# A change to a kernel

A Trainium2 kernel in Tile. Each change is traced through the code before it is run; then its result is given, and at the end why.

## The inputs

From the reference program:

~~~python
D_MODEL = 1024
BATCH = 1
SEQ = 512
DEPTH = 2
CHUNK = 64
EPS = 1e-6
ROPE_THETA = 10000.0
N_BRANCH = 3
GM_GROUPS = 4
GM_GROUP_DIM = 128
GM_WIDTH = GM_GROUPS * GM_GROUP_DIM
GM_BLOCK = 128
ATT_HEADS = 4
ATT_HEAD_DIM = 128
ATT_WIDTH = ATT_HEADS * ATT_HEAD_DIM
IDX_HEADS = 8
IDX_DIM = 64
TOPK_MAX = 256
Q_BLOCK = 128
LRU_BLOCKS = 8
LRU_BLOCK_DIM = 64
LRU_WIDTH = LRU_BLOCKS * LRU_BLOCK_DIM
LRU_CONV = 4
LRU_C = 8.0
FFN_DIM = 2816
FFN_CONV = 3
IN_SIZES = (GM_WIDTH, GM_WIDTH, ATT_WIDTH, ATT_WIDTH, ATT_WIDTH,
            IDX_HEADS * IDX_DIM, IDX_DIM, IDX_HEADS, LRU_WIDTH, LRU_WIDTH)
IN_SPLITS = tuple(int(v) for v in np.cumsum(IN_SIZES)[:-1])
D_IN = int(sum(IN_SIZES))
BRANCH_WIDTH = 512
kernel_name = 'hybrid_gmlp_dsa_rglru_convffn_block'
_first_inputs = setup_inputs
_narrow_inputs = setup_inputs
~~~

The reference program's inputs, by name, type and shape:

~~~text
x: float32 [1, 512, 1024]
c: float32 [1, 1024]
w_mod: float32 [2, 1024, 6144]
b_mod: float32 [2, 6144]
g_pre1: float32 [2, 1024]
g_post1: float32 [2, 1024]
w_in: float32 [2, 1024, 4168]
gm_v_g: float32 [2, 512]
gm_w_s: float32 [2, 4, 128, 128]
gm_b_s: float32 [2, 4, 128]
lru_conv_w: float32 [2, 4, 512]
lru_conv_b: float32 [2, 512]
lru_w_r: float32 [2, 8, 64, 64]
lru_b_r: float32 [2, 512]
lru_w_i: float32 [2, 8, 64, 64]
lru_b_i: float32 [2, 512]
lru_lam: float32 [2, 512]
w_branch: float32 [2, 3, 512, 1024]
w_gate: float32 [2, 1024, 3072]
b_gate: float32 [2, 3072]
w_o: float32 [2, 1024, 1024]
g_pre2: float32 [2, 1024]
g_post2: float32 [2, 1024]
ffn_w_up: float32 [2, 1024, 5632]
ffn_conv_w: float32 [2, 3, 5632]
ffn_conv_b: float32 [2, 5632]
ffn_w_down: float32 [2, 2816, 1024]
~~~

## The kernel

This version passes the check below. Parts that the changes do not touch are left out, as marked.

~~~python
from contextlib import ExitStack
import numpy as np
import concourse.bass as bass
import concourse.tile as tile
from concourse import mybir
from concourse._compat import with_exitstack
F32 = mybir.dt.float32
F32R = mybir.dt.float32r
I32 = mybir.dt.int32
AF = mybir.ActivationFunctionType
ALU = mybir.AluOpType
AX = mybir.AxisListType
P = 128
D = 1024
KT = D // P
SEQ = 512
TB = SEQ // P
DEPTH = 2
FFN = 2816
FT = FFN // P
EPS = 1e-6
# ... lines 22 to 32 stand in the diff
    n += [("lg", j) for j in range(4)]
    n += [("gv", t) for t in range(4)] + [("gu", j) for j in range(4)]
    def branch(b):
        r = []
        for p in range(4):
            r += [("gate", b, 2 * p), ("gate", b, 2 * p + 1), ("br", b, p)]
        return r
    n += branch(2)
    n += [("v", t) for t in range(4)]
    for j in range(4):
        n += [("k", j), ("q", j)]
    n += branch(0) + branch(1)
    n += [("wo", k) for k in range(KT)]
    for j in range(FT):
        n += [("up", j), ("up", FT + j)]
    n += [("dn", k) for k in range(FT)]
    return n
UNITS = unit_names()
NU = len(UNITS)
@with_exitstack
def trunk_kernel(ctx: ExitStack, tc: tile.TileContext, x, cc, wm, wu, cp, rows, gmw, gmb, lruw, cst, out):
# ... lines 54 to 63 stand in the diff
    pp = ctx.enter_context(tc.tile_pool(name="pp", bufs=8, space=bass.MemoryType.PSUM))
    dp = ctx.enter_context(tc.tile_pool(name="dp", bufs=1, space=bass.MemoryType.DRAM))
    ctx.enter_context(tc.manual_schedule())
    V, A_, G_, T_ = nc.vector, nc.scalar, nc.gpsimd, nc.tensor
    cnt = [0]
    def nm(s):
        cnt[0] += 1
        return f"{s}_{cnt[0]}"
# ... lines 72 to 78 stand in the diff
        if acc is None:
            A_.activation(o, i, f, bias=bias, scale=scale)
        else:
            A_.activation(o, i, f, bias=bias, scale=scale, accum_out=acc)
    def copy(o, i, scale=1.0):
        A_.activation(o, i, AF.Copy, scale=scale)
    def tt(o, a, b, op, eng=None):
        (eng or V).tensor_tensor(o, a, b, op)
    def ts(o, a, s1, s2, op0, op1=None, eng=None):
        if op1 is None:
            (eng or V).tensor_scalar(o, a, s1, None, op0=op0)
        else:
            (eng or V).tensor_scalar(o, a, s1, s2, op0=op0, op1=op1)
    def stt(o, a, s, b, op0, op1):
        V.scalar_tensor_tensor(o, a, s, b, op0=op0, op1=op1)
    M, AD, SU = ALU.mult, ALU.add, ALU.subtract
    def mm(o, l, r, start, stop):
        T_.matmul(o, l, r, start=start, stop=stop)
    def mm3(o, l, r, start, stop):
        (lh, ll), (rh, rl) = l, r
        T_.matmul(o, lh, rh, start=start, stop=False)
        T_.matmul(o, ll, rh, start=False, stop=False)
        T_.matmul(o, lh, rl, start=False, stop=stop)
# ... lines 102 to 109 left out
    class Stream:
# ... lines 111 to 117 left out
        def dma(self, upto):
            while self.nd < min(upto, DEPTH * NU):
                t = wp.tile([P, 1024], F32, tag="wst", name=nm("wst"), bufs=NST)
# ... lines 121 to 124 left out
        def conv(self, upto):
            lim = (self.cur if self.hold is None else self.hold) + RB
            while self.ncv < min(upto, lim, DEPTH * NU):
                self.dma(self.ncv + 1)
                t = self.st.pop(self.ncv)
                h = wp.tile([P, 1024], F32R, tag="wh", name=nm("wh"), bufs=RB)
                lo = wp.tile([P, 1024], F32R, tag="wl", name=nm("wl"), bufs=RB)
                copy(h, t)
                tt(lo, t, h.bitcast(F32), SU)
# ... lines 134 to 136 left out
        def extra(self, n):
            for _ in range(n):
                self.dma(self.ncv + 1)
                t = self.st.pop(self.ncv)
                hs, ls = [], []
                for i in range(2):
                    h, lo = S(F32R), S(F32R)
                    sl = slice(i * 512, (i + 1) * 512)
                    copy(h, t[:, sl])
                    tt(lo, t[:, sl], h.bitcast(F32), SU, G_)
                    hs.append(h)
                    ls.append(lo)
                self.w[self.ncv] = Weight(hs, ls)
                self.ncv += 1
                self.dma(self.ncv + 4)
        def get(self, kind):
            assert UNITS[self.cur % NU][0] == kind, (UNITS[self.cur % NU], kind)
            self.conv(self.cur + 1 + LA)
            w = self.w.pop(self.cur)
            self.cur += 1
            return w
    W = Stream()
# ... lines 159 to 170 stand in the diff
                    except StopIteration:
                        self.tasks.remove(t)
                        break
                    if c < 0:
                        t[1] = self.slot - c
# ... lines 176 to 191 stand in the diff
        G_.tensor_tensor(y, h, mhalf, ALU.pow)
        return y
    ks = one.tile([P, NCST], F32, name="ks")
    nc.sync.dma_start(ks[:, :K_CA], cst[:, :K_CA])
    ident = ks[:, K_ID:K_ID + P]
    ones = ks[:, K_ONE:K_ONE + P]
    cos_a, sin_a = ks[:, K_CA:K_CA + 512], ks[:, K_SA:K_SA + 512]
    cos_i, sin_i = ks[:, K_CI:K_CI + 512], ks[:, K_SI:K_SI + 512]
    craw = one.tile([P, KT], F32, name="craw")
# ... lines 201 to 210 stand in the diff
    xd = dp.tile([TB, P, D], F32, name="xd")
    mod = {}
    def row(t, r, half):
        src = rows[r, half * 512:(half + 1) * 512]
        nc.sync.dma_start(t, bass.AP(tensor=src.tensor, offset=src.offset, ap=[[0, P], [1, 512]]))
    def mod_row(l, v, acc, hf, o):
        kind = v % 3
        sl = slice(hf * 512, (hf + 1) * 512)
        b = S()
        row(b, l * 10 + v, hf)
        g = None
        if kind:
            g = S()
            row(g, l * 10 + 6 + (v // 3) * 2 + (kind - 1), hf)
        p = bank()
        mm(p, ones, acc[:, sl], True, True)
        if kind == 0:
            tt(o[:, sl], p, b, AD)
        else:
            if kind == 1:
                stt(b, p, 1.0, b, AD, AD)
            else:
                tt(b, p, b, AD)
            tt(o[:, sl], b, g, M, G_)
    def mod_acc(acc, t, k):
        if k == 0:
            ts(acc, t, cact[:, 0:1], None, M)
        else:
            stt(acc, t, cact[:, k:k + 1], acc, M, AD)
    def mod_task(l, v, key):
        st = {}
        def load(k):
# ... lines 243 to 263 stand in the diff
        hT[0] = one.tile([P, KT, 512], F32R, tag="hh", name=nm("hh"))
        hT[1] = one.tile([P, KT, 512], F32R, tag="hl", name=nm("hl"))
    def sumsq(srcs):
# ... lines 267 to 277 stand in the diff
            t = S()
            sl = slice(hf * 512, (hf + 1) * 512)
            stt(t, xs[hf], y, mod["A", s][:, sl], M, M)
            tt(t, t, mod["B", s][:, sl], AD, G_)
            xa.append(t)
        return xa
    def norm_out(tb, xa):
        for hf in range(2):
            p = bank([P, 4, P])
            for i in range(4):
                T_.transpose(p[:, i, :], xa[hf][:, i * P:(i + 1) * P], ident)
            oh = hT[0][:, hf * 4:hf * 4 + 4, tb * P:(tb + 1) * P]
            ol = hT[1][:, hf * 4:hf * 4 + 4, tb * P:(tb + 1) * P]
            copy(oh, p)
            tt(ol, p, oh.bitcast(F32), SU)
    def hs(k, c0, n):
        return hT[0][:, k, c0:c0 + n], hT[1][:, k, c0:c0 + n]
    def cm(ps, w, c0=0, n=512):
        for k in range(KT):
            mm3(ps[:, c0:c0 + n], w(k * P, P), hs(k, c0, n), k == 0, k == KT - 1)
    carry = []
    def start_halves(kind, n):
        us = []
        for _ in range(n):
            w = W.get(kind)
            p = bank()
            cm(p, w, 0, 256)
            us.append((w, p))
        return us
    def finish_halves(us):
        for w, p in us:
            cm(p, w, 256, 256)
            carry.append(p)
    def col(kind, budget=2.0):
        if carry:
            p = carry.pop(0)
            return p
        p = bank()
        w = W.get(kind)
        cm(p, w)
        return p
    def split(o_h, o_l, src, eng=None):
        copy(o_h, src)
        tt(o_l, src, o_h.bitcast(F32), SU, eng)
    def tok_phase(kind, nk, hl_of, xs, g, s, nxt, store=None):
        ps = [[bank() for _ in range(2)] for _ in range(TB)]
        for k in range(nk - TAIL):
            a = hl_of(k)
            w = W.get(kind)
            for tb in range(TB):
                tsl = slice(tb * P, (tb + 1) * P)
                for hf in range(2):
                    mm3(ps[tb][hf], (a[0][:, tsl], a[1][:, tsl]), w(hf * 512, 512), k == 0, False)
        W.hold = W.cur
        ws = [(hl_of(k), W.get(kind)) for k in range(nk - TAIL, nk)]
        if nxt:
            W.conv(W.cur + 1)
# ... lines 335 to 343 stand in the diff
            og[tb] = []
            for hf in range(2):
                t = S()
                tt(t, ps[tb][hf], g[:, hf * 512:(hf + 1) * 512], M)
                og[tb].append(t)
            y1[tb] = sumsq(ps[tb])
        def s2(tb):
            for hf in range(2):
                stt(xs[tb][hf], og[tb][hf], y1[tb], xs[tb][hf], M, AD)
                if store is not None:
                    nc.sync.dma_start(store[tb, :, hf * 512:(hf + 1) * 512], xs[tb][hf])
            del og[tb]
            if nxt:
                y2[tb] = sumsq(xs[tb])
        def s3(tb):
            xa[tb] = norm_in(xs[tb], y2[tb], s)
# ... lines 360 to 377 stand in the diff
        r = S()
        copy(r[0:64], p[64:128])
        copy(r[64:128], p[0:64])
        d = S()
        tt(d, p, cs, M)
# ... lines 383 to 399 stand in the diff
                    ts(acc[:, :n], acc[:, :n], w, None, M)
                else:
                    stt(acc[:, :n], r[:, :n], w, acc[:, :n], M, AD)
                if h % 2:
                    yield 1.2
# ... lines 405 to 410 stand in the diff
            cur = sc
            for it in range(TOPK // 8):
                m = m8[:, it * 8:it * 8 + 8]
                V.max(m, cur[:, :n])
                if it < TOPK // 8 - 1:
                    V.match_replace(wk[:, :n], m, cur[:, :n], -3.0e38)
                cur = wk
# ... lines 418 to 437 stand in the diff
            for wi_, ob, lst in ((0, O_BR, rr), (1, O_BI, ii)):
                p = bank()
                mm(p, wts[wi_][:, t * P:(t + 1) * P], xc[t], True, True)
# ... lines 441 to 460 stand in the diff
            yield 1.2
            V.tensor_tensor_scan(xc[t], aa[t], ii[t], 0.0, M, AD)
            yield 0.6
        while len(gl) < 4:
            yield -1
        for t in range(4):
            tt(xc[t], xc[t], gl[t], M)
            yh, yl = S(F32R), S(F32R)
            split(yh, yl, xc[t], G_)
# ... lines 470 to 476 stand in the diff
        tt(na, na, lam, ALU.min)
        e = small(4)
        act(e, na, AF.Exp)
        z = small(4)
        V.tensor_scalar(z, e, 2.0, None, op0=AD)
        V.reciprocal(z, z)
        tt(z, z, e, M)
        z2 = small(4)
        tt(z2, z, z, M)
        s = small(4)
        V.memset(s, 2.0 / 17)
# ... lines 488 to 501 stand in the diff
        mv = small(2)
        V.bn_aggr(mv, st)
        h = small(1)
        V.tensor_scalar(h, mv[:, 1:2], EPS, None, op0=AD)
        y = rsqrt(h)
        ts(g, g, mv[:, 0:1], y, SU, M)
    def gmlp_mix(lw, vh, u, ws, bs, res):
        for o in vh:
            ln_tok(o)
            yield 1.2
        while len(u) < 4:
            yield -1
        yield -2
        for g in range(4):
            p = bank([P, 4, P])
            for n in range(4):
                mm(p[:, n, :], vh[n][:, g * P:(g + 1) * P], ws[:, g * P:(g + 1) * P], True, True)
            t = S(shape=[P, 4, P])
            bb = bs[:, g * P:(g + 1) * P][:, None, :].to_broadcast([P, 4, P])
# ... lines 521 to 531 stand in the diff
            n = P * (i + 1)
            q, k = qk[hd]
            p = bank()
            mm(p[:, :n], q[:, i * P:(i + 1) * P], k[:, :n], True, True)
            s = S()
            mx = small(1)
            V.tensor_tensor_reduce(s[:, :n], p[:, :n], bias[i][:, :n], P ** -0.5, -3.0e38, AD, ALU.max, mx)
            nmx = small(1)
            V.tensor_scalar(nmx, mx, -1.0, None, op0=M)
            sm = small(1)
            act(s[:, :n], s[:, :n], AF.Exp, bias=nmx, acc=sm)
            r = small(1)
            V.reciprocal(r, sm)
            ts(s[:, :n], s[:, :n], r, None, M, eng=G_)
            st[hd, i] = s
            if i == TB - 1:
                qk[hd] = None
        def flip(hd, i):
            s = st.pop((hd, i))
            n = P * (i + 1)
            pt = bank()
            for kb in range(i + 1):
                T_.transpose(pt[:, kb * P:(kb + 1) * P], s[:, kb * P:(kb + 1) * P], ident)
            sT = S()
            copy(sT[:, :n], pt[:, :n])
            st[hd, i] = sT
        def values(hd, i):
            sT = st.pop((hd, i))
            if i == 0:
                o[hd] = bank()
            for kb in range(i + 1):
                mm(o[hd][:, i * P:(i + 1) * P], v[kb][:, hd * P:(hd + 1) * P], sT[:, kb * P:(kb + 1) * P],
                   kb == 0, kb == i)
            if i == TB - 1:
                yh, yl = S(F32R), S(F32R)
                p = o.pop(hd)
                copy(yh, p)
                tt(yl, p, yh.bitcast(F32), SU)
# ... lines 570 to 580 stand in the diff
                values(*pairs[n - 3])
            yield 1.0
            yield -1
# ... lines 584 to 599 stand in the diff
        xc = []
        for t in range(4):
            p = col("lx")
            o = S()
            c = lambda tap: lw[:, O_CW + tap * 4 + t:O_CW + tap * 4 + t + 1]
            act(o, p, AF.Identity, bias=lw[:, O_CB + t:O_CB + t + 1], scale=c(3))
            for d in (1, 2, 3):
                stt(o[:, d:], p[:, :512 - d], c(3 - d), o[:, d:], M, AD)
# ... lines 608 to 637 stand in the diff
            act(o, p, AF.Gelu_apprx_tanh)
            gl.append(o)
            B.pump(3.0)
        ws, bs = S(), S()
        nc.sync.dma_start(ws, gmw[l])
        V.memset(ws[64:128].rearrange("p (g t) -> p g t", g=4)[:, :, 0:64], 0.0)
        srcb = gmb[l]
        nc.sync.dma_start(bs, bass.AP(tensor=srcb.tensor, offset=srcb.offset, ap=[[0, P], [1, 512]]))
        def tok_units(kind):
            ps = [bank() for _ in range(TB)]
            for t in range(4):
                w = W.get(kind)
                for tb in range(TB):
                    for i in range(2):
                        k = 2 * t + i
                        mm3(ps[tb], hs(k, tb * P, P), w(i * 512, 512), k == 0, k == KT - 1)
                if t < 3:
                    B.pump(3.0)
            return ps
        vh = []
        for p in tok_units("gv"):
            o = S()
            act(o, p, AF.Gelu_apprx_tanh)
            vh.append(o)
        u, ya = [], []
        mix = gmlp_mix(lw, vh, u, ws, bs, ya)
        B.add(mix, True)
        for t in range(4):
            p = col("gu")
            o = S()
            act(o, p, AF.Gelu_apprx_tanh)
# ... lines 669 to 675 stand in the diff
            for pr in range(4):
                th = []
                for j in (2 * pr, 2 * pr + 1):
                    p = col("gate")
                    t = S()
                    act(t, p, AF.Tanh, bias=bg2[:, b * 8 + j:b * 8 + j + 1], scale=0.5)
                    th.append(t)
                    B.pump(budget)
                if callable(ys):
                    ys = ys()
                w = W.get("br")
                for i in range(2):
                    j = 2 * pr + i
                    p = bank()
                    for k in range(4):
                        mm3(p, w((i * 4 + k) * P, P), ys[k], k == 0, k == 3)
                    if first:
                        m[j] = S()
                        stt(m[j], th[i], 1.0, p, AD, M)
                    else:
                        stt(th[i], th[i], 1.0, p, AD, M)
                        tt(m[j], m[j], th[i], AD, None if last else G_)
                    if last:
                        a, c = S(F32R), S(F32R)
                        copy(a, m[j], 0.5)
                        stt(c, m[j], 0.5, a.bitcast(F32), M, SU)
                        mh[j] = (a, c)
                        m[j] = None
                B.pump(budget)
        def get_yc():
            while len(yc) < 4:
                B.pump(10.0)
            return yc
        branch(2, get_yc, True, False, 2.5)
        del yc[:]
        v = []
        for p in tok_units("v"):
            o = S()
# ... lines 714 to 728 stand in the diff
            B.drain()
            return yb
        branch(1, get_yb, False, True, 2.5)
        B.drain()
        xs = []
        for tb in range(TB):
            xs.append([S(), S()])
            src = x if l == 0 else xd
            for hf in range(2):
# ... lines 738 to 747 stand in the diff
            c = lambda tap: lw[:, O_FW + tap * 44 + j:O_FW + tap * 44 + j + 1]
            act(o, p, AF.Identity, bias=lw[:, O_FB + j:O_FB + j + 1], scale=c(2))
# ... lines 750 to 764 stand in the diff
            aj[k] = None
# ... lines 766 to 812 stand in the diff
        hf, c = divmod(k * P, 512)
        for tb in range(TB):
            T_.transpose(p[:, tb, :], xs0[tb][hf][:, c:c + P], ident)
# ... lines 816 to 833 stand in the diff
    w_o, up, dn = a["w_o"], a["ffn_w_up"], a["ffn_w_down"]
    wu = np.zeros((DEPTH, NU, P, 1024), f)
    def tile_of(w):
        return w.reshape(KT, P, P).transpose(1, 0, 2).reshape(P, 1024)
    def pair_of(w):
        return w.reshape(2, P, 512).transpose(1, 0, 2).reshape(P, 1024)
    for l in range(DEPTH):
        wi = w_in[l]
        for i, u in enumerate(UNITS):
            k, j = u[0], u[1]
            if k in ("lx", "lg", "gu", "q", "k"):
                c0 = {"lx": C_LX, "lg": C_LG, "gu": 0, "q": C_Q, "k": C_K}[k] + j * P
                wu[l, i] = tile_of(wi[:, c0:c0 + P])
            elif k == "qi":
# ... lines 848 to 855 stand in the diff
                wu[l, i] = pair_of(wi[j * 256:(j + 1) * 256, c0:c0 + 512])
            elif k == "gate":
                c0 = j * D + u[2] * P
                wu[l, i] = tile_of(w_gate[l][:, c0:c0 + P])
            elif k == "br":
                w = w_br[l, j][:, u[2] * 256:(u[2] + 1) * 256].reshape(4, P, 2, P)
                wu[l, i] = w.transpose(1, 2, 0, 3).reshape(P, 1024)
            elif k == "wo":
                wu[l, i] = w_o[l][j * P:(j + 1) * P]
            elif k == "up":
                wu[l, i] = tile_of(up[l][:, j * P:(j + 1) * P])
            elif k == "dn":
                wu[l, i] = dn[l][j * P:(j + 1) * P]
    cp = np.zeros((DEPTH, P, NCOL), f)
    def cols(v):
        return v.reshape(-1, P).T
    for l in range(DEPTH):
        c = cp[l]
        c[:, O_CW:O_CW + 16] = cols(a["lru_conv_w"][l])
        c[:, O_CB:O_CB + 4] = cols(a["lru_conv_b"][l])
        c[:, O_BR:O_BR + 4] = cols(a["lru_b_r"][l])
        c[:, O_BI:O_BI + 4] = cols(a["lru_b_i"][l])
        c[:, O_LAM:O_LAM + 4] = cols(a["lru_lam"][l])
        c[:, O_GV:O_GV + 4] = cols(a["gm_v_g"][l])
# ... lines 880 to 886 stand in the diff
        rows[l * 10:l * 10 + 6] = a["b_mod"][l].reshape(6, D)
        for i, n in enumerate(("g_pre1", "g_post1", "g_pre2", "g_post2")):
            rows[l * 10 + 6 + i] = a[n][l]
    gmw = a["gm_w_s"].transpose(0, 3, 1, 2).reshape(DEPTH, P, 512)
    gmb = a["gm_b_s"].reshape(DEPTH, 512)
    lruw = np.zeros((DEPTH, 2, P, 4, P), f)
    for i, n in enumerate(("lru_w_r", "lru_w_i")):
        w = a[n].reshape(DEPTH, 4, 2, 64, 64)
        for e in range(2):
            lruw[:, i, e * 64:(e + 1) * 64, :, e * 64:(e + 1) * 64] = w[:, :, e].transpose(0, 2, 1, 3)
    lruw = lruw.reshape(DEPTH, 2, P, 512)
    k = np.zeros((P, NCST), f)
    k[:, K_ID:K_ID + P] = np.eye(P, dtype=f)
# ... lines 900 to 906 stand in the diff
        cs, sn = np.cos(ang).astype(f), np.sin(ang).astype(f)
        k[:, oc:oc + SEQ] = cs.T[idx]
        k[:, os_:os_ + SEQ] = sn.T[idx] * np.where(p < 64, f(-1), f(1))[:, None]
    return {
        "x": a["x"].reshape(TB, P, D),
        "c": a["c"].reshape(KT, P).T,
        "wm": a["w_mod"],
        "wu": wu, "cp": cp, "rows": rows, "gmw": gmw, "gmb": gmb, "lruw": lruw, "cst": k,
    }
_INS = ["x", "c", "wm", "wu", "cp", "rows", "gmw", "gmb", "lruw", "cst"]
def kernel(**inputs):
    import concourse.bacc as bacc
    from concourse.bass_utils import run_bass_kernel_spmd
    laid = lay_out({n: np.asarray(v) for n, v in inputs.items()})
    nc = bacc.Bacc("TRN2", target_bir_lowering=False, num_devices=1)
    arrays, args = {}, []
    for n in _INS:
        a = np.ascontiguousarray(laid[n])
        arrays[f"in_{n}_dram"] = a
        args.append(nc.dram_tensor(f"in_{n}_dram", a.shape, mybir.dt.from_np(a.dtype), kind="ExternalInput").ap())
    args.append(nc.dram_tensor("out_0_dram", (TB, P, D), F32, kind="ExternalOutput").ap())
# ... lines 928 to 930 left out
    return r.results[0]["out_0_dram"].reshape(1, SEQ, D)
~~~

## The check

Each version is built for the chip and then run in the instruction-level simulator with its race detector on. The run must end, and the outputs must be finite and agree with the reference within bounds. A version can fail by a data race, a semaphore race, a deadlock, NaN or inf, wrong values, a read of memory that it has not written, or a refusal by the build. The simulator fills memory that was never written with NaN and refuses most reads of bytes that still belong to an earlier tile. Tile gives a tile its slot at its first write; tiles of one tag take their slots in the order in which the code first writes them, while other ready work may be reordered; a deadlock over slots is found when the kernel is built. The race detector takes semaphore waits and drains, with what follows from them, as order. Queue order serves between TensorE's matmuls and transposes, except in the row-tile case below; on another engine it does not order a compute instruction's write after an earlier compute instruction's read, whatever the distance. It also counts as data races, when nothing orders them, two engines on one PSUM bank and 32-partition quadrant, reads included; two matmuls from different row tiles of one tiling mode into one bank and quadrant; and two Pool instructions in which different Q7 cores both read or both write the same 16 partitions, the cores being counted from each operand's start partition. A wait on an engine's compute instruction covers its earlier compute instructions. Most reads of SBUF or PSUM bytes last written under another tensor's name are refused, padding included.

## Change 1, to the kernel above

~~~diff
--- before.py
+++ after.py
@@ -22,11 +22,11 @@
 NEG = -1.0e30
 TOPK = 128
 C_Q, C_K, C_V, C_QI, C_KI, C_WI, C_LX, C_LG = 1024, 1536, 2048, 2560, 3072, 3136, 3144, 3656
-O_CW, O_CB, O_BR, O_BI, O_LAM, O_GV, O_BG, O_FW, O_FB, O_WI, O_SH = (
-    0, 16, 20, 24, 28, 32, 36, 60, 192, 236, 300)
-NCOL = 316
-K_ID, K_ONE, K_M, K_CA, K_SA, K_CI, K_SI = 0, 128, 256, 258, 770, 1282, 1794
-NCST = 2306
+O_CW, O_CB, O_BR, O_BI, O_LAM, O_GV, O_BG, O_FW, O_FB, O_SH = (
+    0, 16, 20, 24, 28, 32, 36, 60, 192, 236)
+NCOL = 244
+K_ID, K_ONE, K_M, K_CA, K_SA, K_CI, K_SI = 0, 128, 256, 257, 769, 1281, 1793
+NCST = 2305
 def unit_names():
     n = [("lx", j) for j in range(4)]
     n += [("qi", j) for j in range(4)] + [("ki", 0)]
@@ -54,10 +54,10 @@
     nc = tc.nc
     RB = 5
     LA = 3
-    NS = 39
+    NS = 38
     NST = 6
     TAIL = 4
-    NHALF = 3
+    NHALF = 4
     one = ctx.enter_context(tc.tile_pool(name="one", bufs=1))
     wp = ctx.enter_context(tc.tile_pool(name="wp", bufs=1))
     sp = ctx.enter_context(tc.tile_pool(name="sp", bufs=1))
@@ -72,7 +72,7 @@
     def S(dt=F32, shape=None):
         return sp.tile(shape or [P, 512], dt, tag="S", name=nm("s"), bufs=NS)
     def small(w=8, dt=F32):
-        return sp.tile([P, w], dt, tag="sm", name=nm("sm"), bufs=40)
+        return sp.tile([P, w], dt, tag="sm", name=nm("sm"), bufs=32)
     def bank(shape=None):
         return pp.tile(shape or [P, 512], F32, tag="ps", name=nm("ps"))
     def act(o, i, f, bias=0.0, scale=1.0, acc=None):
@@ -159,12 +159,19 @@
     class Bg:
         def __init__(self):
             self.tasks = []
+            self.low = []
+            self.every = 1
             self.slot = 0
         def add(self, gen, first=False):
             self.tasks.insert(0 if first else len(self.tasks), [gen, 0])
         def pump(self, budget):
             self.slot += 1
+            if self.low and self.slot % self.every == 0:
+                if next(self.low[0], None) is None:
+                    self.low.pop(0)
             for t in list(self.tasks):
+                if t not in self.tasks:
+                    continue
                 while budget > 0 and t[1] <= self.slot:
                     try:
                         c = next(t[0])
@@ -176,16 +183,8 @@
                     else:
                         budget -= c
         def drain(self):
-            for t in self.tasks:
-                for _ in t[0]:
-                    pass
-            self.tasks = []
-        def finish(self, gen):
-            for t in list(self.tasks):
-                if t[0] is gen:
-                    for _ in gen:
-                        pass
-                    self.tasks.remove(t)
+            while self.tasks or self.low:
+                self.pump(100.0)
     B = Bg()
     def rsqrt(h):
         y = small(1)
@@ -201,10 +200,11 @@
     nc.sync.dma_start(craw, cc)
     cact = one.tile([P, KT], F32, name="cact")
     act(cact, craw, AF.Silu)
+    epsc = one.tile([P, 1], F32, name="epsc")
+    G_.memset(epsc, EPS)
     mhalf = one.tile([P, 1], F32, name="mhalf")
     G_.memset(mhalf, -0.5)
     junk = one.tile([P, 512], F32, name="junk")
-    junk2 = one.tile([P, TOPK], F32, name="junk2")
     bias0 = one.tile([P, P], F32, name="bias0")
     G_.memset(bias0, 0.0)
     G_.memset(bias0[0:64, 64:128], NEG)
@@ -243,21 +243,20 @@
             t = wp.tile([P, 1024], F32, tag="wst", name=nm("ms"), bufs=NST)
             nc.sync.dma_start(t, wm[l, k * P:(k + 1) * P, v * D:(v + 1) * D])
             st[k] = t
+        acc = one.tile([P, 1024], F32, tag="acc", name=nm("acc"), bufs=2)
         load(0)
-        acc = one.tile([P, 1024], F32, tag="acc", name=nm("acc"))
-        yield -1
         for k in range(KT):
             if k + 1 < KT:
                 load(k + 1)
             mod_acc(acc, st.pop(k), k)
             yield 1.2
-            yield -1
+        B.add(mod_fin(l, v, key, acc))
+    def mod_fin(l, v, key, acc):
         yield -2
         o = one.tile([P, 1024], F32, tag="BAG"[v % 3], name=nm("mod"))
         for hf in range(2):
             mod_row(l, v, acc, hf, o)
             yield 0.7
-            yield -1
         mod[key] = o
     hT = [None, None]
     def new_h():
@@ -267,11 +266,10 @@
         s = small(2)
         for i, a in enumerate(srcs):
             act(junk, a, AF.Square, acc=s[:, i:i + 1])
-        h0 = small(1)
-        ts(h0, s[:, 0:1], 1.0 / D, EPS, M, AD)
-        h = small(1)
-        stt(h, s[:, 1:2], 1.0 / D, h0, M, AD)
-        return rsqrt(h)
+        h = small(2)
+        act(h[:, 0:1], s[:, 0:1], AF.Identity, bias=epsc, scale=1.0 / D)
+        act(h[:, 1:2], s[:, 1:2], AF.Identity, bias=h[:, 0:1], scale=1.0 / D)
+        return rsqrt(h[:, 1:2])
     def norm_in(xs, y, s):
         xa = []
         for hf in range(2):
@@ -335,9 +333,9 @@
             W.extra(NHALF - 1)
             new_h()
         og, y1, y2, xa = {}, {}, {}, {}
-        def mms(tb):
+        def mms(tb, halves=(0, 1)):
             tsl = slice(tb * P, (tb + 1) * P)
-            for hf in range(2):
+            for hf in halves:
                 for i, (a, w) in enumerate(ws):
                     mm3(ps[tb][hf], (a[0][:, tsl], a[1][:, tsl]), w(hf * 512, 512), False, i == TAIL - 1)
         def s1(tb):
@@ -360,18 +358,22 @@
         def s4(tb):
             norm_out(tb, xa.pop(tb))
         for tb in range(TB):
-            mms(tb)
-            if nxt and tb >= 2:
-                s4(tb - 2)
+            if nxt and tb == TB - 1:
+                mms(tb, (0,))
+                s4(0)
+                mms(tb, (1,))
+            else:
+                mms(tb)
             s1(tb)
+            s2(tb)
             if nxt and tb >= 1:
                 s3(tb - 1)
-            s2(tb)
         W.hold = None
         if nxt:
+            s4(1)
             s3(TB - 1)
-            s4(TB - 2)
             us = start_halves(nxt, NHALF)
+            s4(2)
             s4(TB - 1)
             finish_halves(us)
     def rope(p, cs, sn):
@@ -383,17 +385,23 @@
         tt(r, r, sn, M, G_)
         tt(d, d, r, AD, G_)
         return d
-    def indexer(qi, kih, wi, res):
-        for i in (3, 2, 1):
+    def indexer(qi, kih, wr, res):
+        yield -2
+        wi = one.tile([P, TB, 8], F32, tag="wi", name=nm("wi"))
+        pw = bank([P, TB, 8])
+        for tb in range(TB):
+            T_.transpose(pw[:, tb, :], wr[0:8, tb * P:(tb + 1) * P], ident[0:8, 0:8])
+        V.tensor_copy(wi, pw)
+        wr = None
+        yield -1
+        scs = {}
+        for i in (1, 2, 3):
             n = P * (i + 1)
             acc = S()
             for h in range(8):
                 p = bank()
                 mm(p[:, :n], qi[h // 2][:, i * P:(i + 1) * P], kih[h % 2][:, :n], True, True)
-                if h == 0:
-                    r = acc
-                else:
-                    r = S()
+                r = acc if h == 0 else S()
                 act(r[:, :n], p[:, :n], AF.Relu, scale=0.125)
                 w = wi[:, i, h:h + 1]
                 if h == 0:
@@ -405,6 +413,11 @@
             sc = S()
             copy(sc[:, :n], acc[:, :n], 8.0 ** -0.5)
             G_.memset(sc[0:64, n - 64:n], NEG)
+            scs[i] = sc
+        del qi[:], kih[:]
+        for i in (1, 2, 3):
+            n = P * (i + 1)
+            sc = scs.pop(i)
             yield 0.1
             wk = S()
             m8 = one.tile([P, TOPK], F32, tag="m8", name=nm("m8"))
@@ -418,20 +431,19 @@
                 yield 1.2 * n / 512
             t = m8[:, TOPK - 1:TOPK]
             need = small(1)
-            V.tensor_scalar(junk2[:, :TOPK], m8, t, None, op0=ALU.is_equal, op1=AD, accum_out=need)
             eq = S()
             gt = S()
+            V.tensor_scalar(eq[:, :TOPK], m8, t, None, op0=ALU.is_equal, op1=AD, accum_out=need)
             ts(eq[:, :n], sc[:, :n], t, None, ALU.is_equal)
             ts(gt[:, :n], sc[:, :n], t, 1.0, ALU.is_gt, SU)
             V.tensor_tensor_scan(wk[:, :n], eq[:, :n], eq[:, :n], 0.0, AD, ALU.max)
             yield 1.4
             stt(wk[:, :n], wk[:, :n], need, eq[:, :n], ALU.is_le, M)
             tt(gt[:, :n], gt[:, :n], wk[:, :n], AD)
-            b = S()
-            ts(b[:, :n], gt[:, :n], -NEG, None, M)
-            res[i] = b
+            ts(gt[:, :n], gt[:, :n], -NEG, None, M)
+            res[i] = gt
             yield 1.4
-    def lru(l, xc, lw, wts, gl, res):
+    def lru(xc, lw, s84, wts, gl, res):
         rr, ii = [], []
         yield -2
         for t in range(4):
@@ -441,20 +453,19 @@
                 o = S()
                 act(o, p, AF.Sigmoid, bias=lw[:, ob + t:ob + t + 1])
                 lst.append(o)
-            yield 0.1
-        sp8, sp4 = softplus(lw)
+            yield 1.2
         aa = []
         for t in range(4):
             tt(ii[t], ii[t], xc[t], M, G_)
             a = S()
-            act(a, rr[t], AF.Exp, scale=sp8[:, t:t + 1])
-            act(rr[t], rr[t], AF.Tanh, scale=sp4[:, t:t + 1])
+            act(a, rr[t], AF.Exp, scale=s84[:, t:t + 1])
+            act(rr[t], rr[t], AF.Tanh, scale=s84[:, 4 + t:5 + t])
             aa.append(a)
-            yield 0.5
+            yield 1.2
         for t in range(4):
             V.tensor_scalar(rr[t], rr[t], 1e-34, None, op0=ALU.max)
             act(rr[t], rr[t], AF.Sqrt)
-            yield 0.5
+            yield 0.6
         for t in range(4):
             stt(rr[t], aa[t], 1.0, rr[t], AD, M)
             tt(ii[t], ii[t], rr[t], M)
@@ -470,7 +481,7 @@
             res.append((yh, yl))
             gl[t] = None
             yield 0.6
-    def softplus(lw):
+    def softplus(lw, s84):
         lam = lw[:, O_LAM:O_LAM + 4]
         na = small(4)
         V.tensor_scalar(na, lam, -1.0, None, op0=M)
@@ -488,14 +499,13 @@
         for k in (15, 13, 11, 9, 7, 5, 3, 1):
             tt(s, s, z2, M)
             V.tensor_scalar(s, s, 2.0 / k, None, op0=AD)
+            yield -1
         tt(s, s, z, M)
         m = small(4)
         V.tensor_scalar(m, lam, -1.0, 0.0, op0=M, op1=ALU.max)
         tt(s, s, m, AD)
-        s8, s4 = small(4), small(4)
-        V.tensor_scalar(s8, s, -8.0, None, op0=M)
-        V.tensor_scalar(s4, s, 4.0, None, op0=M)
-        return s8, s4
+        V.tensor_scalar(s84[:, 0:4], s, -8.0, None, op0=M)
+        V.tensor_scalar(s84[:, 4:8], s, 4.0, None, op0=M)
     def ln_tok(g):
         st = small(6)
         V.bn_stats(st, g)
@@ -521,11 +531,9 @@
             stt(t, p, lw[:, O_GV + g:O_GV + g + 1], bb, M, AD)
             t2 = t.rearrange("p a b -> p (a b)")
             tt(t2, t2, u[g], M, G_)
-            yh, yl = S(F32R), S(F32R)
-            split(yh, yl, t2, G_)
-            res.append((yh, yl))
+            res.append(t2)
             yield 0.7
-    def attention(qk, v, bias, res):
+    def attention(qk, at, v, bias, res):
         pairs = [(hd, i) for hd in range(4) for i in range(TB)]
         st, o = {}, {}
         def score(hd, i):
@@ -570,11 +578,10 @@
                 res[hd] = (yh, yl)
         for n in range(len(pairs) + 3):
             if n < len(pairs):
-                while len(qk) <= pairs[n][0]:
+                hd, i = pairs[n]
+                while len(qk) <= hd or B.slot < at[hd] + 3 or i not in bias:
                     yield -1
-                if pairs[n][1] == 0:
-                    yield -2
-                score(*pairs[n])
+                score(hd, i)
             if 2 <= n < len(pairs) + 2:
                 flip(*pairs[n - 2])
             if n >= 3:
@@ -584,16 +591,20 @@
     def mods(lst):
         for l, v, key in lst:
             yield from mod_task(l, v, key)
-    def layer(l, lw):
-        if lw is None:
-            lw = one.tile([P, NCOL], F32, tag="lw", name=nm("lw"), bufs=2)
-            nc.sync.dma_start(lw, cp[l])
-        bg2 = one.tile([P, 24], F32, tag="bg2", name=nm("bg2"))
+    par = {}
+    def prepare(l):
+        lw = one.tile([P, NCOL], F32, tag="lw", name=nm("lw"), bufs=2)
+        nc.sync.dma_start(lw, cp[l])
+        yield -2
+        bg2 = one.tile([P, 24], F32, tag="bg2", name=nm("bg2"), bufs=2)
         V.tensor_scalar(bg2, lw[:, O_BG:O_BG + 24], 0.5, None, op0=M)
-        wih = one.tile([P, 64], F32R, tag="wih", name=nm("wih"))
-        wil = one.tile([P, 64], F32R, tag="wil", name=nm("wil"))
-        copy(wih, lw[:, O_WI:O_WI + 64])
-        tt(wil, lw[:, O_WI:O_WI + 64], wih.bitcast(F32), SU)
+        s84 = one.tile([P, 8], F32, tag="s84", name=nm("s84"), bufs=2)
+        yield from softplus(lw, s84)
+        par[l] = (lw, bg2, s84)
+    def layer(l):
+        lw, bg2, s84 = par.pop(l)
+        B.low.append(mods([(l, 2, ("G", 0)), (l, 4, ("A", 1)), (l, 3, ("B", 1))]))
+        B.every = 2
         lrw = [S(), S()]
         for i in range(2):
             nc.sync.dma_start(lrw[i], lruw[l, i])
@@ -608,30 +619,28 @@
             xc.append(o)
             B.pump(2.5)
         yc, gl = [], []
-        B.add(lru(l, xc, lw, lrw, gl, yc))
+        B.add(lru(xc, lw, s84, lrw, gl, yc))
         del xc, lrw
         qi = []
         for j in range(4):
             qi.append(rope(col("qi"), cos_i, sin_i))
             B.pump(2.0)
-        kr = rope(col("ki"), cos_i, sin_i)
-        pw = bank([P, TB, 8])
-        for tb in range(TB):
-            for k in range(KT):
-                mm3(pw[:, tb, :], hs(k, tb * P, P), (wih[:, k * 8:k * 8 + 8], wil[:, k * 8:k * 8 + 8]),
-                    k == 0, k == KT - 1)
-        wi = one.tile([P, TB, 8], F32, tag="wi", name=nm("wi"))
-        V.tensor_copy(wi, pw)
-        kih = []
-        for e in range(2):
-            t = S()
-            act(t, kr, AF.Identity, scale=ks[:, K_M + e:K_M + e + 1])
-            kih.append(t)
+        p = col("ki")
+        kr = rope(p, cos_i, sin_i)
+        wr = S()
+        copy(wr[0:32], p[32:64])
+        k1 = S()
+        G_.memset(k1, 0.0)
+        copy(k1[32:64], kr[0:32])
+        copy(k1[96:128], kr[64:96])
+        k0 = S()
+        act(k0, kr, AF.Identity, scale=ks[:, K_M:K_M + 1])
+        kih = [k0, k1]
+        B.pump(2.0)
         bias = {0: bias0}
-        idx = indexer(qi, kih, wi, bias)
-        del qi, kih, kr
+        idx = indexer(qi, kih, wr, bias)
+        del qi, kih, kr, k0, k1, wr
         B.add(idx)
-        B.pump(2.0)
         for t in range(4):
             p = col("lg")
             o = S()
@@ -669,7 +678,6 @@
             u.append(o)
             B.pump(3.0)
         del vh, u, ws, bs
-        B.add(mods([(l, 2, ("G", 0)), (l, 4, ("A", 1)), (l, 3, ("B", 1))]))
         m = [None] * 8
         mh = [None] * 8
         def branch(b, ys, first, last, budget):
@@ -714,15 +722,19 @@
             copy(o, p)
             v.append(o)
         yb = [None] * 4
-        B.finish(idx)
-        qk = []
-        B.add(attention(qk, v, bias, yb), True)
+        qk, at = [], []
+        B.add(attention(qk, at, v, bias, yb), True)
         for j in range(4):
             kk = rope(col("k"), cos_a, sin_a)
             B.pump(2.0)
             qk.append((rope(col("q"), cos_a, sin_a), kk))
+            at.append(B.slot)
             B.pump(2.0)
         v = kk = None
+        for g in range(4):
+            yh, yl = S(F32R), S(F32R)
+            split(yh, yl, ya[g], G_)
+            ya[g] = (yh, yl)
         branch(0, ya, False, False, 2.5)
         del ya[:]
         def get_yb():
@@ -738,10 +750,13 @@
                 nc.sync.dma_start(xs[tb][hf], src[tb, :, hf * 512:(hf + 1) * 512])
         tok_phase("wo", KT, lambda k: mh[k], xs, mod["G", 0], 1, "up")
         del mh[:]
+        if l + 1 < DEPTH:
+            B.add(prepare(l + 1))
         lst = [(l, 5, ("G", 1))]
         if l + 1 < DEPTH:
             lst += [(l + 1, 1, ("A", 0)), (l + 1, 0, ("B", 0))]
-        B.add(mods(lst))
+        B.low.append(mods(lst))
+        B.every = 1
         aj = []
         def conv3(p, j):
             o = S()
@@ -750,15 +765,6 @@
             for d in (1, 2):
                 stt(o[:, d:], p[:, :512 - d], c(2 - d), o[:, d:], M, AD)
             return o
-        for j in range(FT):
-            zg = conv3(col("up"), j)
-            act(zg, zg, AF.Silu)
-            B.pump(1.3)
-            zv = conv3(col("up"), FT + j)
-            tt(zg, zg, zv, M, G_)
-            aj.append(zg)
-            B.pump(1.3)
-        B.drain()
         def act_split(k):
             yh, yl = S(F32R), S(F32R)
             split(yh, yl, aj[k])
@@ -766,47 +772,77 @@
             return yh, yl
         pre = {}
         def hl_of(k):
-            for kk in range(k, min(k + 2, FT)):
+            for kk in range(k, min(k + 3, FT)):
                 if kk not in pre:
                     pre[kk] = act_split(kk)
             return pre.pop(k)
+        for j in range(FT):
+            if j == FT - 1:
+                pre[0] = act_split(0)
+                pre[1] = act_split(1)
+            zg = conv3(col("up"), j)
+            act(zg, zg, AF.Silu)
+            B.pump(1.5)
+            zv = conv3(col("up"), FT + j)
+            tt(zg, zg, zv, M, G_)
+            aj.append(zg)
+            B.pump(1.5)
+        B.drain()
         last = l == DEPTH - 1
         tok_phase("dn", FT, hl_of, xs, mod["G", 1], 0, None if last else "lx", out if last else xd)
     def big(tag, n):
         return wp.tile([P, 1024], F32, tag=tag, name=nm("m0"), bufs=n)
     m0 = {}
-    for i, v in enumerate((1, 0)):
+    def load0(i, v):
         for k in range(KT):
             n = i * KT + k
             t = big("wst", NST) if n < NST else big("wh", RB) if n < NST + RB else big("wl", RB)
             nc.sync.dma_start(t, wm[0, k * P:(k + 1) * P, v * D:(v + 1) * D])
             m0[v, k] = t
-        if i == 0:
-            xs0 = []
-            for tb in range(TB):
-                xs0.append([S(), S()])
-                for hf in range(2):
-                    nc.sync.dma_start(xs0[tb][hf], x[tb, :, hf * 512:(hf + 1) * 512])
-            lw0 = one.tile([P, NCOL], F32, tag="lw", name=nm("lw"), bufs=2)
-            nc.sync.dma_start(lw0, cp[0])
-    acc = one.tile([P, 1024], F32, tag="acc", name=nm("acc"))
+    rr0 = {}
+    for r in (1, 6):
+        for hf in range(2):
+            rr0[r, hf] = S()
+            nc.sync.dma_start(rr0[r, hf][0:1, :], rows[r:r + 1, hf * 512:(hf + 1) * 512])
+    load0(0, 1)
+    xs0 = []
+    for tb in range(TB):
+        xs0.append([S(), S()])
+        for hf in range(2):
+            nc.sync.dma_start(xs0[tb][hf], x[tb, :, hf * 512:(hf + 1) * 512])
+    prep = prepare(0)
+    next(prep)
+    load0(1, 0)
+    g0 = []
+    for hf in range(2):
+        p = bank()
+        mm(p, ones[0:1, :], rr0[6, hf][0:1, :], True, True)
+        g = S()
+        copy(g, p)
+        g0.append(g)
+    acc = one.tile([P, 1024], F32, tag="acc", name=nm("acc"), bufs=2)
     for k in range(KT):
         mod_acc(acc, m0.pop((1, k)), k)
     oa = one.tile([P, 1024], F32, tag="A", name=nm("mod"))
     for hf in range(2):
-        mod_row(0, 1, acc, hf, oa)
-    accb = one.tile([P, 1024], F32, tag="acc", name=nm("acc"))
+        sl = slice(hf * 512, (hf + 1) * 512)
+        p = bank()
+        mm(p, ones[0:1, :], rr0[1, hf][0:1, :], True, False)
+        mm(p, ones, acc[:, sl], False, True)
+        stt(oa[:, sl], p, 1.0, g0[hf], AD, M)
     ys = [sumsq(xs0[tb]) for tb in range(TB)]
-    for hf in range(2):
-        for tb in range(TB):
-            stt(xs0[tb][hf], xs0[tb][hf], ys[tb], oa[:, hf * 512:(hf + 1) * 512], M, M)
+    accb = one.tile([P, 1024], F32, tag="acc", name=nm("acc"), bufs=2)
+    todo = [(hf, tb) for hf in range(2) for tb in range(TB)]
     for k in range(KT):
+        hf, tb = todo[k]
+        stt(xs0[tb][hf], xs0[tb][hf], ys[tb], oa[:, hf * 512:(hf + 1) * 512], M, M)
         mod_acc(accb, m0.pop((0, k)), k)
+    for _ in prep:
+        pass
     W.dma(LA)
     nc.sync.dma_start(ks[:, K_CA:], cst[:, K_CA:])
     W.conv(LA)
     new_h()
-    pc = bank()
     hb = []
     def turn(k):
         p = bank([P, TB, P])
@@ -816,18 +852,19 @@
         hb.append(p)
     for k in range(KT - 1):
         turn(k)
+    pc = bank()
     for k in range(KT):
         mm(pc[:, k:k + 1], accb[:, k * P:(k + 1) * P], ones[:, 0:1], True, True)
+    turn(KT - 1)
     bc = small(8)
-    tt(bc, pc[:, :8], lw0[:, O_SH:O_SH + 8], AD)
-    turn(KT - 1)
+    tt(bc, pc[:, :8], par[0][0][:, O_SH:O_SH + 8], AD)
     for k in range(KT):
         p = hb[k].rearrange("p a b -> p (a b)")
         act(hT[0][:, k, :], p, AF.Identity, bias=bc[:, k:k + 1])
         stt(hT[1][:, k, :], p, bc[:, k:k + 1], hT[0][:, k, :].bitcast(F32), AD, SU)
-    del hb, xs0, m0
+    del hb, xs0, g0, rr0
     for l in range(DEPTH):
-        layer(l, lw0 if l == 0 else None)
+        layer(l)
 def lay_out(a):
     f = np.float32
     w_in, w_gate, w_br = a["w_in"], a["w_gate"], a["w_branch"]
@@ -848,8 +885,10 @@
                 w = wi[:, C_QI + j * P:C_QI + (j + 1) * P].reshape(D, 2, 2, 32).transpose(0, 2, 1, 3)
                 wu[l, i] = tile_of(w.reshape(D, P))
             elif k == "ki":
-                w = wi[:, C_KI:C_KI + 64]
-                w = np.concatenate([w[:, :32], w[:, :32], w[:, 32:], w[:, 32:]], 1)
+                w = np.zeros((D, P), f)
+                w[:, 0:32] = wi[:, C_KI:C_KI + 32]
+                w[:, 32:40] = wi[:, C_WI:C_WI + 8]
+                w[:, 64:96] = wi[:, C_KI + 32:C_KI + 64]
                 wu[l, i] = tile_of(w)
             elif k in ("gv", "v"):
                 c0 = 512 if k == "gv" else C_V
@@ -880,7 +919,6 @@
         c[:, O_BG:O_BG + 24] = cols(a["b_gate"][l])
         c[:, O_FW:O_FW + 132] = cols(a["ffn_conv_w"][l])
         c[:, O_FB:O_FB + 44] = cols(a["ffn_conv_b"][l])
-        c[:, O_WI:O_WI + 64] = w_in[l][:, C_WI:C_WI + 8].reshape(KT, P, 8).transpose(1, 0, 2).reshape(P, 64)
         c[:, O_SH:O_SH + 8] = cols(a["b_mod"][l][:D])
     rows = np.zeros((DEPTH * 10, D), f)
     for l in range(DEPTH):
@@ -900,7 +938,6 @@
     k[:, K_ONE:K_ONE + P] = 1.0
     p = np.arange(P)
     k[:, K_M] = (p % 64) < 32
-    k[:, K_M + 1] = (p % 64) >= 32
     for oc, os_, dim, idx in ((K_CA, K_SA, 128, p % 64), (K_CI, K_SI, 64, p % 32)):
         inv = (f(1.0) / (f(10000.0) ** (np.arange(0, dim, 2, dtype=f) / f(dim)))).astype(f)
         ang = (np.arange(SEQ, dtype=f)[:, None] * inv[None, :]).astype(f)
~~~

### Trace

1. Hunks in diff order.
 - Constants: O_WI goes, O_SH moves to 236, NCOL is 244, the K_ offsets after K_M drop by one, NCST is 2305.
 - NS is 38, NHALF is 4, `small` has 32 slots.
 - `Bg` gains `low` and `every`; `finish` goes; `drain` becomes repeated pumps.
 - `epsc` is added, `junk2` removed.
 - `mod_task`: acc gets 2 slots, and its tail moves to `mod_fin`, a separate task.
 - `sumsq` runs on ScalarE.
 - `tok_phase` reorders s1..s4 and splits mms(3).
 - The indexer receives `wr`, transposes it, and does all scores before the top-k.
 - lru and softplus: `s84` is passed in and the yields change.
 - gmlp results stay unsplit until branch 0; attention gates on `at` and `bias`.
 - `prepare` replaces the per-layer parameter loads; the mods go on `B.low`.
 - The ki unit carries the wi columns; `k0` and `k1` are built separately.
 - The up loop, the prologue and `lay_out` follow suit.

2. Column layouts. O_FB is 192 and 44 wide, so it ends at 236 = O_SH; 236+8 = 244 = NCOL. K_M = 256 is one wide, K_CA = 257, and K_SI+512 = 1793+512 = 2305 = NCST. The only removed column, K_M+1, had its reader removed too. Closed.

3. Packed ki. Does each head see the right rows? `w[:, 0:32]`, `w[:, 32:40]` and `w[:, 64:96]` put ki halves on partitions 0-31 and 64-95, and wi on 32-39. `rope` swaps 0-63 with 64-127, so kr is right on 0-31 and 64-95. The mask of `k0` keeps exactly those. `k1` is zeroed, then `copy(k1[32:64], kr[0:32])` and `copy(k1[96:128], kr[64:96])` fill the odd head's rows, matching the qi order (half, head, 32). `wr[0:32]` is written from `p[32:64]`; the transpose reads rows 0-7 of it, giving [128, 8] per block at disjoint columns of one bank. All of `pw` is written before `V.tensor_copy(wi, pw)`. Closed.

4. `sumsq`. h[:,0] = s0/D + EPS, and h[:,1] = s1/D + h[:,0]. `epsc` is memset before use. Same value as before. Closed.

5. `tok_phase`. s3(0) runs at tb=1 and s4(0) at tb=3. s4(0) takes two banks last read by s1(0). `start_halves` covers tokens 0-255, and s4(0) and s4(1) both precede it. Four held banks plus two for each s4 make at most six. For the weights, `W.conv(W.cur + 1)` gives one and `W.extra(3)` three, so four halves are ready. Later gets convert c+4, c+5 and c+6 into ring slots last used by the tail: four live of RB=5. Closed.

6. Prologue bias row. `mm(p, ones[0:1, :], rr0[1, hf][0:1, :], True, False)` and `mm(p, ones, acc[:, sl], False, True)` write the same 128×512 bank region, the first with start. `g0` comes from the same one-row broadcast. `next(prep)` issues the lw DMA; `for _ in prep` finishes it before `par[0][0]` is read. Closed.

7. The acc ring. `acc = one.tile(..., tag="acc", ..., bufs=2)` is written by `mod_acc`, but its last read is in `mod_row`, inside `mod_fin`, which `B.add(mod_fin(l, v, key, acc))` puts at the tail of the tasks. Meanwhile `mods` on `B.low` goes straight to the next mod_task, outside the budget. Can a third acc be written before the first `mod_fin` has been emitted?

8. The low side for layer 0. B.slot starts at 0 and `B.every = 2`, so low step n runs at slot 2n. Each mod_task yields eight times. Step 9 (slot 18) adds fin1 and writes acc2. Step 17 (slot 34) adds fin2 and writes acc3. So fin1 has to be emitted between slots 18 and 34.

9. Slots in `layer`: lx 1-4, qi 5-8 (budget 2.0), ki 9 (2.0), lg 10-13 (3.0), gv 14-16 (3.0), gu 17-20 (3.0), branch 2 slots 21-32 (2.5, three per pr), v 33-35 (3.0). `while budget > 0 and t[1] <= self.slot` serves tasks in list order and reaches a later one only with budget left.

10. lru. It yields -2 at slot 5 and works from 7. Its costs are 4×1.2, 4×1.2, 4×0.6, 4×(1.2+0.6) and 4×0.6, 21.6 in all. Slots 7-9 take 7.2 and slots 10-13 take 3.0, 3.0, 3.6 and 3.0, leaving 1.8 for slot 14. It ends there, so `get_yc` adds no pump. At slot 14 idx is first reached and yields -2; at slot 16 it emits wi and yields -1.

11. idx against mix. Slot 17 goes to mix (3×1.2). Slot 18: mix 1.2, then -1, and idx takes two 1.2 steps; fin1 was added at this slot and gets nothing. Slots 19, 20 and 21: mix yields only negatives or is waiting, and idx takes three steps each, reaching 11 of its 12 score steps. Slot 22: mix takes 4×0.7. Slot 23: mix ends, idx does its 12th score step, 0.1 and two 0.6 steps.

12. Remaining cost of idx after slot 23, from `yield 1.2 * n / 512` inside the 16-trip loop: i=1, 14×0.6 + 2.8 = 11.2; i=2, 0.1 + 16×0.9 + 2.8 = 17.3; i=3, 0.1 + 16×1.2 + 2.8 = 22.1. The total is 50.6, with no negative yield among them. Slots 24-32 can take at most 9×(2.5+1.4) = 35.1, overshoot included, and slot 33 at most 4.4: 39.5. That is below 50.6, so idx uses the whole budget of every pump. fin1 has not been visited even once when slot 34 begins.

13. What happens at slot 34. `tok_units("v")` makes its second pump. The low branch runs before the task loop, so step 17 emits `ts(acc, t, cact[:, 0:1], None, M)` into acc3 while acc1 and acc2 are both unread by `mm(p, ones, acc[:, sl], True, True)`. Two slots, three live tiles. Could an earlier acc be the one freed? The prologue's acc and accb were already displaced by acc1 and acc2; acc1 is the only next candidate, and its reader is emitted later.

14. Could the reader run ahead anyway? The kernel enters `tc.manual_schedule()`, so Vector work follows the order of the code. The acc3 write waits for fin1's matmul. That matmul stands behind the remaining v, k, q and attention matmuls on TensorE, and from the first q unit on their operands need Vector results emitted after acc3: `tt(lo, t, h.bitcast(F32), SU)` for each weight, the rope products, and the indexer's bias. The wait closes a cycle. The Trainium skill's VectorE and TensorE pages give no reordering that would break it: Vector is strict FIFO and matmuls complete in program order. The former code kept one acc but ran its `mod_row` in the same generator before the next acc, so it had no such overlap.

15. Remaining places. `drain` would terminate in Python, since every waiter's condition is eventually met by a pump, so the fault is in slots rather than in the host loop. Attention's `i not in bias` wait is met when idx finishes. In the up phase `every` is 1, and tasks there hold only the small `prepare` and the fins, so the ring moves quickly. The S ring with `W.extra(3)` needs 12 tiles rather than 8; no total is formed.

16. Weighing. Layout, rope packing, banks and weight ring close. The acc ring does not: in layer 0 acc3 is written before fin1 is emitted, on every schedule, with a margin of about 11 budget units. The forecast is a slot deadlock on tag "acc", found when the kernel is built.

Verdict before the run: it deadlocks (chance of passing: 8 in 100).

### Result

The version deadlocked.

~~~text
DeadlockException: Deadlock detected!
Tile acc_414_2006 (needed by I-2011, InstTensorScalarPtr from kernel.py::89) is waiting for a slot of tag 'acc' of pool 'one' (bufs=2); all of that tag's slots are held by acc_242_1181, acc_96_429.
Tile wst_419_2022 (needed by I-2023, InstDMACopy from kernel.py::122) is waiting for a slot of tag 'wst' of pool 'wp' (bufs=6); all of that tag's slots are held by ms_415_2007, ms_416_2009, wst_390_1852, wst_394_1890, wst_408_1941, wst_413_1980.
If the tiles on a line above must be live at the same time, raise bufs= for their tag or give some of them another tag.
  line 965, in kernel: with tile.TileContext(nc) as tc:
~~~

## Trying a fix

Steps 7 and 13 found it: acc_414_2006 is acc3, whose first write I-2011 needs a slot that acc_96_429 (acc1) and acc_242_1181 (acc2) hold. The wst_419_2022 line follows from it: ms_415_2007 and ms_416_2009 feed acc3. Each `mod_fin` must precede the next-but-one acc.

~~~diff
--- before.py
+++ after.py
@@ -251,5 +251,5 @@
             mod_acc(acc, st.pop(k), k)
             yield 1.2
-        B.add(mod_fin(l, v, key, acc))
+        B.add(mod_fin(l, v, key, acc), True)
     def mod_fin(l, v, key, acc):
         yield -2
~~~

Placed first, fin1 yields -2 at slot 18 and emits both rows from slot 20, before acc3 at slot 34; a task added ahead of it later can delay it only briefly. With `every` at 1 there are still eight slots between accs. No space is added. `idx` loses 1.4 budget units per fin, but attention waits for `bias`. The main risk is a fault in the later phases that the deadlock hid, such as S slots or a race. Chance of passing: 68 in 100.

The patched version passed the check.

The run confirms that placing `mod_fin` first removes the deadlock, with no second fault behind it; the patched version was not run on a chip. The patch cures the order and keeps the two slots, `B.low` and the separate task. It gives up only the old place in the queue: a fin is now served before older tasks. Making the next mod task wait until fewer than two accs await readers would be another way, which was not run.

## Why change 1 failed

A tag's slot is freed only once its tile's last access is done; the rule comes from the message and from how a tile pool shares slots among tiles of one tag. Under `manual_schedule()` a waiting write holds back the Vector work behind it. Before the change, `mod_row` ran in the same generator before the next `acc`, so one slot was enough.

On a chip. The build stops while the instructions are being ordered, so no program exists and nothing reaches a chip.

The trace in hindsight. The forecast of a deadlock was right; steps 8 to 13 decided it. The counts recount: 50.6 left for the indexer against at most 39.5 of budget. Step 10's slots "3.0, 3.0, 3.6 and 3.0, leaving 1.8" hold only in exact arithmetic; 3.0-1.2-1.2-0.6 leaves a tiny positive remainder in floating point, so 0.6 is left, and the lru still ends at slot 14. Step 5's "make at most six" counts one `s4` at a time: four held banks plus two each for `s4(2)` and `s4(TB - 1)` are eight tiles, which `bufs=8` holds. Step 2's "only removed column" passes over the 64 columns of `O_WI`, whose readers `wih` and `wil` were removed too. The doubt of step 15 over the S ring is settled by the patched version, which passed. The pumps and yields that steps 9 to 12 count all stand in the printed kernel and diff.

To carry over. When a tile's last reader is moved into a separately queued background task, count the pump slots until that task emits the reader against the slot at which the producer writes the tile that needs the same ring slot again.
